# A change to a kernel

A Trainium2 kernel in Tile. Each change is traced through the code before it is run; then its result is given, and at the end why.

## The inputs

From the reference program:

~~~python
D_MODEL = 1024
BATCH = 1
SEQ = 1024
DEPTH = 4
N_MIXERS = 3
EPS = 1e-6
N_A = (DEPTH + 2) // 3
N_B = (DEPTH + 1) // 3
N_C = DEPTH // 3
HG_HEADS = 8
HG_DK = D_MODEL // HG_HEADS
HG_DV = D_MODEL // HG_HEADS
HG_CHUNK = 64
HG_IN = 4 * D_MODEL
SW_HEADS = 16
SW_KV_HEADS = 4
SW_GROUP = SW_HEADS // SW_KV_HEADS
SW_DH = 64
SW_WINDOW = 128
SW_BLOCK = 128
SW_QW = SW_HEADS * SW_DH
SW_KVW = SW_KV_HEADS * SW_DH
SW_IN = 2 * SW_QW + 2 * SW_KVW
ROPE_THETA = 10000.0
POS_OFFSET_MAX = 4096
GD_QK_HEADS = 8
GD_V_HEADS = 16
GD_DK = 128
GD_DV = 128
GD_CONV = 4
GD_CHUNK = 64
GD_QKW = GD_QK_HEADS * GD_DK
GD_VW = GD_V_HEADS * GD_DV
GD_QKV = 2 * GD_QKW + GD_VW
GD_IN = GD_QKV + GD_VW + 2 * GD_V_HEADS
kernel_name = 'hybrid_hgrn2_swa_sink_gdn_interleaved'
~~~

The reference program's inputs, by name, type and shape:

~~~text
x: float32 [1, 1024, 1024]
c: float32 [1, 1024]
positions: int32 [1, 1024]
hgrn_lb: float32 [4, 1024]
ada_w: float32 [4, 1024, 3072]
ada_b: float32 [4, 3072]
norm_g: float32 [4, 1024]
hg_in_w: float32 [2, 1024, 4096]
hg_out_w: float32 [2, 1024, 1024]
hg_onorm: float32 [2, 128]
sw_in_w: float32 [1, 1024, 2560]
sw_out_w: float32 [1, 1024, 1024]
sw_qnorm: float32 [1, 64]
sw_knorm: float32 [1, 64]
sw_sinks: float32 [1, 16]
gd_in_w: float32 [1, 1024, 6176]
gd_out_w: float32 [1, 2048, 1024]
gd_conv_w: float32 [1, 4, 4096]
gd_a_log: float32 [1, 16]
gd_dt_bias: float32 [1, 16]
gd_onorm: float32 [1, 128]
~~~

## The kernel

This version passes the check below. Parts that the changes do not touch are left out, as marked.

~~~python
import math
from contextlib import ExitStack, nullcontext
import numpy as np
import concourse.bass as bass
import concourse.tile as tile
from concourse import mybir
from concourse.masks import make_identity
from concourse._compat import with_exitstack
F32 = mybir.dt.float32
F32R = mybir.dt.float32r
BF16 = mybir.dt.bfloat16
I32 = mybir.dt.int32
U8 = mybir.dt.uint8
AF = mybir.ActivationFunctionType
ALU = mybir.AluOpType
AX = mybir.AxisListType
PSUM = bass.MemoryType.PSUM
P = 128
T = 1024
D = 1024
KT = D // P
HT = 512
NC = HT // P
EPS = 1e-6
RSQRT_MAGIC = float(0x5F3759DF)
RAW, WB = 3, 4
NB = {"n_acc": 1, "n_sq": 2}
GB = {"k": 5, "q": 4, "kt": 4, "v": 4, "tmp": 2, "tb": 4, "of": 2, "f256": 4, "ot": 1}
SB = {"q": 2, "tmp": 4, "qhi": 2, "pth": 2, "sm": 2, "zs": 2, "of": 3}
EO, EW, EV = 60, 150, 300
PRH, PRS, PR = 150, 200, (150, 150)
# ... lines 32 to 38 stand in the diff
        pass
def chain(*gs):
    for g in gs:
        yield from g
def take(g, n):
    for _ in range(n):
        c = next(g, None)
        if c is None:
            return
        yield c
def weave(tc, *streams):
    live = [[g, tot, b, e - b, b, pr] for g, tot, b, e, pr in streams]
    while live:
        s = min(live, key=lambda x: x[4])
        if s[5]:
            with tc.high_priority(offset=s[5]):
                c = next(s[0], None)
        else:
            c = next(s[0], None)
        if c is None:
# ... lines 59 to 61 left out
class Trunk:
    def __init__(self, ctx, tc, ins):
        self.ctx, self.tc, self.nc, self.ins = ctx, tc, tc.nc, ins
        pool = lambda name, bufs=1, **k: ctx.enter_context(tc.tile_pool(name=name, bufs=bufs, **k))
        self.const = pool("const")
        self.big = pool("big")
        self.wp = pool("wp")
# ... lines 69 to 73 left out
        self.xd = self.dram.tile([D, T], F32, name="xd")
        self.od = [self.dram.tile([D * (1 + n), T], F32, name=f"od{n}") for n in range(2)]
        self.pd = self.dram.tile([D, T], F32, name="pd")
        self.zd = self.dram.tile([2 * D, T], F32, name="zd")
        self.hhi, self.hlo = [None, None], [None, None]
        self.x = [None, None]
        self.oo, self.pre, self.last, self.parts = {}, {}, iter(()), 0
        self.piece = self.hold = None
    def hslot(self, name):
        return self.big.tile([P, KT, HT], F32R, name=name, tag="h", bufs=4)
    def xslot(self, name, dt=F32):
        return self.big.tile([P, KT, HT], dt, name=name, tag="x", bufs=2)
    def open_x(self, hf):
        self.x[hf] = self.xslot(f"x{hf}")
    def early(self, g, pe=0):
        self.pw, self.pe = EW, pe
        with self.tc.high_priority(offset=EO):
            drain(g)
        self.pw = self.pe = 0
# ... lines 93 to 95 left out
    def spill_x(self, hf):
        sl = slice(hf * HT, (hf + 1) * HT)
        self.nc.sync.dma_start(self.xd.rearrange("(k p) t -> p k t", p=P)[:, :, sl], self.x[hf])
    def fill_x(self, hf):
        sl = slice(hf * HT, (hf + 1) * HT)
# ... lines 101 to 104 left out
    def tied(self, mms):
        with self.burst():
            first = mms[0]()
            with self.tc.issue_after(first.ins):
                for m in mms[1:]:
                    m()
    def apart(self, mms):
        with self.tc.issue_after(self.mm.ins):
            self.tied(mms)
    def psum(self, tag, name, bufs):
        return self.ps.tile([P, HT], F32, name=name, tag=tag, bufs=bufs)
    def proj_ps(self, name):
        self.np_ = (self.np_ + 1) % self.pb
        return self.psum("ta" if self.np_ == 2 else "proj", name, 1 if self.np_ == 2 else 2)
# ... lines 119 to 128 left out
    def load_w(self, src, scale=None, pool=None):
        nc, pool = self.nc, pool or self.wp
        shape = list(src.shape)
        raw = self.wp.tile([P, HT], F32, name="w_raw", tag="raw", bufs=RAW)
        hi = pool.tile([P, HT], F32R, name="w_hi", tag="whi", bufs=WB)
        lo = pool.tile([P, HT], F32R, name="w_lo", tag="wlo", bufs=WB)
        raw, hi, lo = (x[:, :math.prod(shape[1:])] for x in (raw, hi, lo))
        if len(shape) == 3:
            raw, hi, lo = (x.rearrange("p (a b) -> p a b", a=shape[1]) for x in (raw, hi, lo))
        with self.tc.high_priority(offset=self.pw):
            nc.sync.dma_start(raw, src)
            if scale is None:
                nc.scalar.copy(hi, raw)
# ... lines 142 to 152 left out
    def load_wide(self, w, c0, pool):
        return [self.load_w(w[:, k, c0:c0 + HT], None, (None, pool)[k % 2]) for k in range(KT)]
    def preload(self, w, cols):
        w = w.rearrange("(k p) n -> p k n", p=P)
        self.pre.update((c0, self.load_cols(w, c0)) for c0 in cols)
# ... lines 158 to 162 left out
    def setup(self, tmp):
        nc, const, ins = self.nc, self.const, self.ins
# ... lines 165 to 170 left out
        nc.sync.dma_start(rows[0:32, :], ins["norm_g"].rearrange("l (k p) -> (l k) p", p=P))
        nc.sync.dma_start(rows[32:64, :], ins["hgrn_lb"].rearrange("l (k p) -> (l k) p", p=P))
        nc.sync.dma_start(rows[64:72, :], ins["c"].rearrange("o (k p) -> (o k) p", p=P))
        nc.sync.dma_start(rows[72:74, :], ins["hg_onorm"])
        nc.sync.dma_start(rows[74:75, :], ins["gd_onorm"])
        brows = tmp.tile([96, P], F32, name="brows")
        nc.sync.dma_start(brows, ins["ada_b"].rearrange("l (k p) -> (l k) p", p=P))
        self.par = const.tile([P, 96], F32, name="par")
        pt = self.psum("tr", "par_ps", 1)
# ... lines 180 to 184 left out
        self.cT = self.par[:, 64:72]
# ... lines 186 to 209 left out
    def conv_taps(self, sp):
        nc = self.nc
        rows = sp.tile([P, P], F32, name="taps_in")
        nc.sync.dma_start(rows, self.ins["gd_conv_w"][0].rearrange("j (c p) -> (j c) p", p=P))
        pt = self.psum("tr", "taps_ps", 1)
        nc.tensor.transpose(pt[:, :P], rows, self.ident)
        self.taps = self.const.tile([P, P], F32, name="taps")
        nc.vector.tensor_copy(self.taps, pt[:, :P])
    def level_masks(self):
        nc, const = self.nc, self.const
        si, ti, a, b = (self.np.tile([P, P], I32, name=f"lm{n}") for n in range(4))
        nc.gpsimd.iota(si, pattern=[[0, P]], base=0, channel_multiplier=1)
        nc.gpsimd.iota(ti, pattern=[[0, NC], [1, 32]], base=0, channel_multiplier=0)
        nc.vector.tensor_scalar(si, si, 31, None, ALU.bitwise_and)
        lmask = const.tile([P, 7 * 64], U8, name="lmask")
        self.eye32 = const.tile([P, P], F32, name="eye32")
        nc.vector.tensor_tensor(a, ti, si, ALU.subtract)
        nc.vector.tensor_scalar(self.eye32, a, 0, None, ALU.is_equal)
        self.lmask, o = {}, 0
        for l, nb in ((0, 2), (1, 4), (3, 4)):
            j = 1 << l
            nc.vector.tensor_scalar(a, si, l, None, ALU.logical_shift_right)
            nc.vector.tensor_scalar(b, ti, l, None, ALU.logical_shift_right)
            nc.vector.tensor_tensor(a, b, a, ALU.subtract)
            for n in range(1, nb):
                w = P * (nb - n) // nb
                m = lmask[:, o:o + w].rearrange("p (q b j) -> p q b j", b=nb - n, j=j)
# ... lines 237 to 252 stand in the diff
                pt = self.proj_ps("x_ps")
                for k in range(4):
# ... lines 255 to 261 stand in the diff
        nc = self.nc
        o = out.rearrange("o t d -> (o t) d")
        for g in range(2):
            xs = self.hslot("x_out").bitcast(F32)
            for c in range(NC):
                t0 = (hf * NC + c) * P
                xo = xs[:, c, :]
                pt = self.proj_ps("xo_ps")
                for k in range(4):
                    nc.tensor.transpose(pt[:, k * P:(k + 1) * P], self.x[hf][:, 4 * g + k, c * P:(c + 1) * P], self.ident)
                (nc.scalar.copy if c % 2 else nc.vector.tensor_copy)(xo, pt)
                nc.sync.dma_start(o[t0:t0 + P, g * HT:(g + 1) * HT], xo)
    def rope_tables(self, sp):
        nc, ins = self.nc, self.ins
        tmp = lambda name: sp.tile([P, 8, 32], F32, name="rope_" + name)
        pi = sp.tile([8, P], I32, name="pos_i", tag="pos_i", bufs=1)
        pf = sp.tile([8, P], F32, name="pos_f", tag="pos_f", bufs=1)
        nc.sync.dma_start(pi, ins["positions"].rearrange("o (n p) -> (o n) p", p=P))
        nc.vector.tensor_copy(pf, pi)
        pt = self.psum("tr", "pos_ps", 1)
        nc.tensor.transpose(pt[:, :8], pf, self.ident[:8, :8])
        pos = sp.tile([P, 8], F32, name="pos", tag="pos", bufs=1)
        nc.vector.tensor_copy(pos, pt[:, :8])
        invf = sp.tile([P, 32], F32, name="invf", tag="invf", bufs=1)
# ... lines 286 to 291 left out
        big = 12582912.0
# ... lines 293 to 302 left out
        nc.vector.tensor_scalar(cs, ang, math.pi / 2, None, ALU.add)
        nc.vector.scalar_tensor_tensor(cs, n_, -2 * math.pi, cs, ALU.mult, ALU.add)
        nc.vector.tensor_scalar(cs, cs, lim, -lim, ALU.min, ALU.max)
        nc.vector.tensor_scalar(ang, ang, lim, -lim, ALU.min, ALU.max)
        nc.scalar.activation(ang, ang, AF.Sin)
        nc.scalar.activation(cs, cs, AF.Sin)
        self.rope = []
        for nm, sc in (("sw_qnorm", 0.125), ("sw_knorm", 1.0)):
            g = sp.tile([P, 64], F32, name="g_" + nm, tag="g_" + nm, bufs=1)
            nc.sync.dma_start(g, ins[nm].to_broadcast([P, 64]))
            if sc != 1.0:
                nc.vector.tensor_scalar(g, g, sc, None, ALU.mult)
            cs_ = sp.tile([P, 1024], F32, name="cg_" + nm)
            cg, sg = (cs_[:, a * 512:(a + 1) * 512].rearrange("p (a b) -> p a b", a=8) for a in range(2))
            gb = g.rearrange("p (a b) -> p a b", a=2)
            for a in range(2):
                o = slice(a * 32, a * 32 + 32)
                gg = lambda b: gb[:, b:b + 1, :].to_broadcast([P, 8, 32])
                nc.vector.tensor_tensor(cg[:, :, o], cs, gg(a), ALU.mult)
                nc.vector.tensor_tensor(sg[:, :, o], ang, gg(1 - a), ALU.mult)
# ... lines 323 to 346 stand in the diff
            self.nc.vector.tensor_scalar(acc, w, c, None, ALU.mult)
        else:
            self.nc.vector.scalar_tensor_tensor(acc, w, c, acc, ALU.mult, ALU.add)
    def ada(self, i, parts):
        nc = self.nc
        w = self.ins["ada_w"][i].rearrange("(k p) n -> p k n", p=P)
        p0, p1 = parts[0], parts[-1] + 1
        red = self.adap.tile([P, 3, 16], F32, name="ada_red", tag="red", bufs=1)[:, :p1 - p0]
        for part in parts:
            acc = self.adap.tile([P, HT], F32, name="ada_acc", tag="acc", bufs=1)
            for k in range(KT):
                wt = self.wp.tile([P, HT], F32, name="ada_w", tag="raw", bufs=RAW)
                nc.sync.dma_start(wt, w[:, k, part * HT:(part + 1) * HT])
                self.ada_step(acc, wt, k)
                yield 1
            at = self.wp.tile([P, HT], F32, name="ada_t", tag="raw", bufs=RAW)
            nc.vector.transpose(at, acc)
            nc.vector.tensor_reduce(red[:, part - p0, :], at.rearrange("p (j r) -> p j r", r=32), AX.X, ALU.add)
            if part == parts[-1]:
                pm = self.psum("tr", "ada_ps", 1)[:, :16 * (p1 - p0)]
                nc.tensor.matmul(pm, self.eye32, red.rearrange("p a j -> p (a j)"), start=True, stop=True)
                pv = pm.rearrange("p (a m) -> p a m", m=4)
                for m in range(4):
                    ms = slice(m * 32, (m + 1) * 32)
# ... lines 371 to 374 left out
    def ada_cols(self, i, part, acc):
        nc = self.nc
        pm = self.psum("tr", "ada_ps", 1)
        for j in range(4):
            nc.tensor.matmul(pm[:, j:j + 1], acc[:, j * P:(j + 1) * P], self.ones[:acc.shape[0], 0:1], start=True, stop=True)
        c0 = part * 4
        nc.vector.tensor_tensor(self.mod[:, i, c0:c0 + 4], pm[:, 0:4], self.adab[:, i * 24 + c0:i * 24 + c0 + 4], ALU.add)
        if part in (2, 3):
            self.scales(i, c0 - 8, 4)
# ... lines 384 to 390 left out
    def norm_stats(self, hf, ssq=None):
        nc = self.nc
        x = self.x[hf]
        tmp = lambda name: self.np.tile([P, HT], F32, name=name, tag=name, bufs=NB[name])
        ms = self.sm.tile([P, NC], F32, name="n_ms", tag="n_ms", bufs=2)
        if ssq is None:
            acc = tmp("n_acc")
            for k in range(KT):
                if k == 0:
                    nc.scalar.activation(acc, x[:, k, :], AF.Square)
                else:
                    sq = tmp("n_sq")
                    nc.scalar.activation(sq, x[:, k, :], AF.Square)
                    nc.vector.tensor_tensor(acc, acc, sq, ALU.add)
            pc = self.psum("tr", "n_ps", 1)
            for c in range(NC):
                nc.tensor.matmul(pc[:, c:c + 1], acc[:, c * P:(c + 1) * P], self.ones[:, 0:1], start=True, stop=True)
            ssq = pc[:, 0:NC]
        nc.vector.tensor_scalar(ms, ssq, 1.0 / D, EPS, ALU.mult, ALU.add)
        r = self.rsqrt(ms, NC, "n")
        dg = tmp("n_sq").rearrange("p (c t) -> p c t", c=NC)
        nc.vector.tensor_tensor(dg, self.ident[:, None, :].to_broadcast([P, NC, P]), r[:, :, None].to_broadcast([P, NC, P]), ALU.mult)
        rb = self.psum("o", "n_rb", 1)
        nc.tensor.matmul(rb, self.ones, dg.rearrange("p c t -> p (c t)"), start=True, stop=True)
        return rb
    def norm_apply(self, i, hf, rb):
        nc = self.nc
        x = self.x[hf]
        self.hhi[hf], self.hlo[hf] = self.hslot("hhi"), self.hslot("hlo")
        hhi, hlo = self.hhi[hf], self.hlo[hf]
        for k in range(KT):
            t = self.psum("lev", "n_t", 2)
            G, S = self.gcol[:, i, k:k + 1], self.shift(i, k)
            nc.vector.scalar_tensor_tensor(t, x[:, k, :], G, rb, ALU.mult, ALU.mult)
            self.piece = nc.scalar.activation(hhi[:, k, :], t, AF.Identity, bias=S)
            nc.vector.scalar_tensor_tensor(hlo[:, k, :], t, S, hhi[:, k, :].bitcast(F32), ALU.add, ALU.subtract)
            yield 1
    def proj_fm(self, w, c0, evac, halves=(0, 1)):
        w = self.pre.pop(c0, None) or self.load_cols(w, c0)
        for hf in halves:
            ps = self.proj_ps("proj_ps")
            for k in range(KT):
                a = [x[:, k % 4, :] for x in w[k // 4]]
                self.mm3(ps, a, (self.hhi[hf][:, k, :], self.hlo[hf][:, k, :]), k == 0, k == KT - 1)
# ... lines 435 to 440 left out
    def rest(self, i, w_out, ks, os, hf, scale=None):
        ws = [[self.load_w(w_out[k * P:(k + 1) * P, a * HT:(a + 1) * HT], scale) for a in range(2)] for k in ks]
        for j in range(KT):
# ... lines 444 to 450 left out
    def gdn(self, i, side):
        nc, ins = self.nc, self.ins
        w_in = ins["gd_in_w"][0].rearrange("(k p) n -> p k n", p=P)
        st = ExitStack()
        gp = st.enter_context(self.tc.tile_pool(name="gdn", bufs=1, reuse_waits="tile"))
        U, H, C = 8, 16, 8
        bufs = GB
# ... lines 458 to 461 left out
        wab = gp.tile([P, 2 * KT, 64], F32R, name="gd_wab", tag="blk", bufs=1)[:, :KT, :]
        raw = self.wp.tile([P, HT], F32, name="w_raw", tag="raw", bufs=RAW)[:, :KT * 32].rearrange("p (k n) -> p k n", k=KT)
        nc.sync.dma_start(raw, w_in[:, :, 6144:6176])
        nc.scalar.copy(wab[:, :, 0:32], raw)
# ... lines 466 to 472 left out
        def decays():
            ab = tl("tmp")
            abT = gp.tile([P, T], F32, name="gd_abT", tag="blk", bufs=1)[:64]
            for hf in range(2):
                ps = self.proj_ps("ab_ps")[:64]
                with self.burst():
                    for k in range(KT):
                        nc.tensor.matmul(ps, wab[:, k, :], self.hhi[hf][:, k, :], start=k == 0, stop=False)
                        nc.tensor.matmul(ps, wab[:, k, :], self.hlo[hf][:, k, :], start=False, stop=k == KT - 1)
                nc.scalar.copy(abT[:, hf * HT:(hf + 1) * HT], ps)
            pt = self.psum("tr", "abt_ps", 1)
# ... lines 484 to 488 left out
            nc.scalar.copy(ab2, p4[:, 1])
# ... lines 490 to 494 left out
            nc.sync.dma_start(par[:, 0:16], ins["gd_a_log"].to_broadcast([P, H]))
            nc.sync.dma_start(par[:, 16:32], ins["gd_dt_bias"].to_broadcast([P, H]))
# ... lines 497 to 517 left out
            pd = self.psum("lev", "d_ps", 2)
# ... lines 519 to 526 left out
            pt = self.psum("tr", "dt_ps", 1)
# ... lines 528 to 535 left out
        def conv(dd, hf, ps, ct, out):
# ... lines 537 to 543 left out
            with self.tc.issue_after(self.hold.ins) if self.hold else nullcontext():
                nc.scalar.copy(xs[:, 3:], ps)
# ... lines 546 to 549 left out
            for j in (2, 1, 0):
                last = nc.vector.scalar_tensor_tensor(y, xs[:, j:j + HT], w(j), y, ALU.mult, ALU.add)
            self.piece = None
            with self.tc.issue_after(last.ins):
                drain(take(self.last, self.parts))
# ... lines 555 to 557 left out
        def trans(x, name):
            pt = self.psum("tr", name, 1)
            for c in range(NC):
                cs = slice(c * P, (c + 1) * P)
                nc.tensor.transpose(pt[:, cs], x[:, cs], self.ident)
            return pt
        def sumsq(dd, pt, c0):
            sq = tl("tb")
            for c in range(NC):
                cs = slice(c * P, (c + 1) * P)
                nc.scalar.activation(sq[:, cs], pt[:, cs], AF.Square, accum_out=dd["ms"][:, c0 + c:c0 + c + 1])
        def proj_kq(u, dd, halves=((0, 1),)):
# ... lines 570 to 572 left out
            def ev_k(hf, ps):
# ... lines 574 to 577 left out
                nc.scalar.copy(dd["kt"][hf], pt)
# ... lines 579 to 583 left out
            for hv in halves:
                yield from self.proj_fm(w_in, D + u * P, ev_k, hv)
# ... lines 586 to 596 left out
            hs = slice(2 * u * C, 2 * (u + 1) * C)
# ... lines 598 to 604 left out
        def proj_v(u, dd):
            for a in range(2):
                def ev(hf, ps):
# ... lines 608 to 611 left out
                    for c in range(NC):
                        cs = slice(c * P, (c + 1) * P)
                        nc.scalar.activation(v[:, cs], pt[:, cs], AF.Copy, scale=dd["ir"][:, hf * NC + c:hf * NC + c + 1])
                yield from self.proj_fm(w_in, 2 * D + (2 * u + a) * P, ev)
        def proj_z(u, dd, halves=(0, 1)):
            for a in range(2):
# ... lines 618 to 622 left out
                yield from self.proj_fm(w_in, 4 * D + (2 * u + a) * P, ev, halves)
        def inverse(u, dd):
# ... lines 625 to 630 left out
            for hf in range(2):
                k, q = dd["k"][hf], dd["q"][hf]
                pk = self.psum("lev", "kk_ps", 2)
                pq = self.psum("lev", "qk_ps", 2)
                for c in range(NC):
                    cs = slice(c * P, (c + 1) * P)
# ... lines 637 to 639 left out
                for a in range(2):
# ... lines 641 to 649 left out
                    for c in range(NC):
                        cs = slice(c * P, (c + 1) * P)
                        nc.vector.scalar_tensor_tensor(ut[:, cs], pk[:, cs], col(dd["gn"], a, hf * NC + c), e2[:, cs], ALU.mult, ALU.mult)
                    uv = ut.rearrange("p (c i) -> p c i", c=NC)
                    for b in range(4):
                        bs = slice(b * 32, b * 32 + 32)
# ... lines 656 to 667 left out
            for j in range(31):
                n, m = 31 - j, j // 2 + 1
                pr = prod[:, :n * m].rearrange("p (i m) -> p i m", i=n)
                nc.vector.tensor_tensor(pr, Av[:, j, j + 1:, None].to_broadcast([P, n, m]), Tv[:, j:j + 1, 0:m].to_broadcast([P, n, m]), ALU.mult)
                nc.vector.tensor_tensor(Tv[:, j + 1:, 0:m], Tv[:, j + 1:, 0:m], pr, ALU.add)
# ... lines 673 to 681 left out
            nc.scalar.copy(Tc.rearrange("p g (m s) -> p g s m", s=2), Tp)
# ... lines 683 to 685 left out
            R = [slice(b * 32, b * 32 + 32) for b in range(4)]
            lo, up = slice(0, 64), slice(64, 128)
            uv = uq[:, 0:4, :].rearrange("p g (c i) -> p (g c) i", c=NC)
            bank = lambda name, m: self.psum("lev", name, 2).rearrange("p (g m) -> p g m", m=m)
# ... lines 690 to 695 left out
            nc.scalar.copy(Z[R[1], :, 0:32], za[R[1]])
# ... lines 697 to 705 left out
            nc.scalar.copy(Z[R[1], :, 0:32], za[R[1]])
# ... lines 707 to 714 left out
            nc.scalar.copy(Z[up, 0:8], z[up])
# ... lines 716 to 720 left out
            nc.scalar.copy(uv[lo, 0:8, up], z[lo])
            nc.vector.tensor_copy(uv[lo, 8:16, up], z[up])
            yield 2200
        def finish(u, dd, hf, ot, ms):
# ... lines 725 to 732 left out
            for a in range(2):
# ... lines 734 to 737 left out
                dst = place(od, 2 * u + a, hf).rearrange("(b q) (d t) -> d q b t", b=4, d=4)
                for d in range(4):
                    nc.sync.dma_start(dst[d], ob[d * 32:(d + 1) * 32].rearrange("q (b t) -> q b t", b=4))
                yield 1
        def scan(u, dd):
            S = None
            f256 = lambda name: gp.tile([P, 256], F32, name="gd_" + name, tag="f256", bufs=bufs["f256"])
            hd = [slice(a * P, (a + 1) * P) for a in range(2)]
            for n in range(C):
# ... lines 747 to 750 left out
                cs = slice(c * P, (c + 1) * P)
                po = self.psum("o", "w_ps", 1)
                qse = None
                if S is not None:
                    pks = self.psum("s", "ks_ps", 1)
# ... lines 756 to 769 left out
                if n < C - 1:
                    pS = self.psum("ta", "S_ps", 1)
# ... lines 772 to 793 left out
        w_out, od, on = ins["gd_out_w"][0], self.od[1], self.par[:, 74:75]
        ds = [dict() for _ in range(U)]
        self.parts = 4
        self.early(chain(proj_kq(0, ds[0], ((0,),)), proj_z(1, ds[1], (0,)), proj_z(2, ds[2], (0,))), EV)
        drain(self.last)
        self.spill_x(1)
        decays()
        drain(proj_kq(0, ds[0], ((1,),)))
        weave(self.tc, (inverse(0, ds[0]), 34300, 0, 0.85, 100),
              (chain(proj_z(0, ds[0], (1,)), proj_v(0, ds[0]), proj_z(1, ds[1], (1,)), proj_kq(1, ds[1])), 62400, 0, 1, 0))
        self.pb = 2
        for u in range(U):
            cs = [proj_z(x, ds[x], hv) for x, *hv in ZL[u]]
            tot = 10400 * sum(len(z) - 1 for z in ZL[u])
            if u + 2 < U:
                cs.append(proj_kq(u + 2, ds[u + 2]))
                tot += 20800
            if u + 1 < U:
                cs.append(proj_v(u + 1, ds[u + 1]))
                tot += 20800
            st_ = [(scan(u, ds[u]), 18000, 0, 1, PR[0])]
            if u + 1 < U:
                st_.append((inverse(u + 1, ds[u + 1]), 34300, 0, 1, PR[1]))
            else:
                self.fill_x(0)
                cs += [self.out_load(od, 0, KT, 0, gp, "tmp", 2, (self.zd, "tb", bufs["tb"])), self.out_mm(i, w_out, 0, KT, 0, on), self.out_load(od, 0, KT, 1, gp, "tmp", 2, (self.zd, "tb", bufs["tb"]))]
                tot += 41600
            weave(self.tc, *st_, (chain(*cs), tot, 0, 1, 0), (take(side, NS[2]), NS[2], 0, 1, 0))
        drain(side)
        st.close()
        st = ExitStack()
        tp = st.enter_context(self.tc.tile_pool(name="gdo", bufs=1, reuse_waits="tile"))
        self.fill_x(1)
        yield chain(self.out_mm(i, w_out, 0, KT, 1, on), self.out_load(od, KT, KT, 0, tp, "o_in", 3, (self.zd, "o_z", 3)),
                    self.out_mm(i, w_out, KT, KT, 0, on), self.out_load(od, KT, KT, 1, tp, "o_in", 3, (self.zd, "o_z", 3)))
        yield self.out_mm(i, w_out, KT, KT, 1, on)
        st.close()
        self.pb = 3
    def hgrn2(self, i, side):
        j = i // 3
        w_in = self.ins["hg_in_w"][j].rearrange("(k p) n -> p k n", p=P)
        w_out, od, on = self.ins["hg_out_w"][j], self.od[0], self.par[:, 72 + j:73 + j]
# ... lines 836 to 839 left out
        bufs = {"X": 1, "q": 3, "f": 2, "kg": 3, "qf": 3, "tmp": 3, "zs": 4, "kht": 1, "k0": 2}
        def tl(tag, dt=F32):
            return mp.tile([P, HT], dt, name=f"hg_{tag}", tag=tag, bufs=bufs[tag])
        def proj(h, d, parts, halves=(0, 1)):
            def ev_q(hf, ps):
                sg = tl("tmp")
                nc.scalar.activation(sg, ps, AF.Sigmoid)
                d["q", hf] = mp.tile([P, NG, 48], F32, name="hg_q", tag="q", bufs=bufs["q"])
                gr = lambda x: x.rearrange("p (g t) -> p g t", g=NG)
                nc.vector.tensor_tensor(d["q", hf][:, :, :32], gr(ps), gr(sg), ALU.mult)
            def ev_f(hf, ps):
                f, kg, qf, k0 = tl("f"), tl("kg"), tl("qf"), tl("k0")
                nc.scalar.activation(f, ps, AF.Sigmoid)
                nc.scalar.activation(k0, ps, AF.Sigmoid, scale=-1.0)
                if i:
                    om, lb = self.omlb[:, h:h + 1], self.lb[:, h:h + 1]
                    nc.vector.tensor_scalar(f, f, om, lb, ALU.mult, ALU.add)
                    nc.vector.tensor_scalar(k0, k0, om, None, ALU.mult)
                f2, k2, g2 = (x.rearrange("p (n b) -> p n b", b=2) for x in (f, k0, kg))
                nc.scalar.copy(g2[:, :, 1], k2[:, :, 1])
                nc.vector.tensor_tensor(g2[:, :, 0], k2[:, :, 0], f2[:, :, 1], ALU.mult)
                q = d["q", hf]
                qv = q[:, :, :32].rearrange("p g (n b) -> p g n b", b=2)
                fv, wv = (x.rearrange("p (g n b) -> p g n b", g=NG, b=2) for x in (f, qf))
                nc.vector.tensor_tensor(q[:, :, 32:], qv[:, :, :, 1], fv[:, :, :, 1], ALU.mult)
                nc.vector.tensor_tensor(wv[:, :, :, 0], qv[:, :, :, 0], fv[:, :, :, 0], ALU.mult)
                nc.vector.tensor_tensor(wv[:, :, :, 1], q[:, :, 32:], fv[:, :, :, 0], ALU.mult)
                d["f", hf], d["kg", hf], d["qf", hf], d["k0", hf] = f, kg, qf, k0
            def ev_z(hf, ps):
                sg = tl("tmp")
                nc.scalar.activation(sg, ps, AF.Sigmoid)
                d["zs", hf] = tl("zs")
                nc.vector.tensor_tensor(d["zs", hf], ps, sg, ALU.mult)
            for p in parts:
                yield from self.proj_fm(w_in, "qfvz".index(p) * D + h * P, {"q": ev_q, "f": ev_f, "z": ev_z}[p], halves)
# ... lines 875 to 878 left out
        def proj_v(m):
            def ev(tt, ps):
                hf, c = divmod(tt, NC)
# ... lines 882 to 884 left out
                nc.scalar.copy(vs[hf][:, c, m * HT:m * HT + n], ps[:, :n])
                if m:
                    nc.scalar.copy(v7[hf][:, c, :], ps[:, n:])
            yield from self.proj_wide(self.load_wide(w_in, 2 * D + m * HT, mp), ev, range(2 * NC))
# ... lines 889 to 891 left out
        def gate():
            h, hf, z = pend.pop()
            rows = (slice(h * P, (h + 1) * P), slice(hf * HT, (hf + 1) * HT))
# ... lines 895 to 898 left out
        def mix(h, d, halves=(0, 1)):
            S = d.get("S")
            for hf in halves:
                q, f, kg, qf = (d[x, hf] for x in ("q", "f", "kg", "qf"))
# ... lines 903 to 906 left out
                def products(*xks):
                    pl = self.psum("lev", "lev_ps", 2)[:, :192 * len(xks)].rearrange("p (n t) -> p n t", t=192)
                    def mm(n, c, g):
                        (x, k), gs = xks[n], slice(g * 32, (g + 1) * 32)
# ... lines 911 to 916 left out
                for l in (1, 3, 5):
                    j = 1 << l
                    nq = HT // (4 * j)
                    qv, kv = (x.rearrange("p (n b j) -> p n b j", b=4, j=j) for x in (qf, kg))
# ... lines 921 to 925 left out
                    nc.scalar.copy(xv[:, :, 0:3, :], qv[:, :, 1:4, :])
# ... lines 927 to 941 left out
                    else:
                        for g in range(4):
                            gs = slice(g * 32, (g + 1) * 32)
                            nc.gpsimd.tensor_copy(at[gs, :, gs], A[gs].rearrange("p (c t) -> p c t", c=NC))
                        pl = self.psum("lev", "lev_ps", 2).rearrange("p (c b t) -> p c b t", c=NC, t=32)
                        def mm(c, k, g, x, b):
                            return nc.tensor.matmul(pl[g * 32:(g + 1) * 32, c, b], kg[:, c * P + k * 32:c * P + (k + 1) * 32], xv[:, c, x, :], start=True, stop=True)
                        self.tied([lambda c=c, m=m: mm(c, *m) for c in range(NC) for m in (
                            (0, 3, slice(6, 7), slice(3, 4)), (0, 0, slice(0, 4, 3), slice(1, 3)),
                            (1, 1, slice(1, 5, 3), slice(2, 4)), (2, 2, slice(2, 3), slice(3, 4)))])
                        for k, g, b0, b1 in ((0, 0, 1, 3), (1, 1, 2, 4), (2, 2, 3, 4), (0, 3, 3, 4)):
                            nc.scalar.copy(at[k * 32:(k + 1) * 32, :, b0 * 32:b1 * 32], pl[g * 32:(g + 1) * 32, :, b0:b1, :].rearrange("p c b t -> p c (b t)"))
# ... lines 954 to 965 left out
                pt = self.psum("tr", "kh_ps", 1)
                for c in range(NC):
                    cs = slice(c * P, (c + 1) * P)
# ... lines 969 to 971 left out
                nc.scalar.copy(kht, pt)
                po = self.psum("o", "o_ps", 1)
                ssq = mp.tile([P, NC], F32, name="hg_ssq", tag="hg_ssq", bufs=2)
                on = tl("tmp")
                for c in range(NC):
                    cs = slice(c * P, (c + 1) * P)
                    if S is not None:
                        nc.tensor.matmul(po[:, cs], qf[:, cs], S, start=True, stop=False)
                    nc.tensor.matmul(po[:, cs], at[:, c, :], v[:, c, :], start=S is None, stop=True)
                    yield 436
                    if not (hf == 1 and c == NC - 1):
                        pS = self.psum("s", "s_ps", 1)
# ... lines 984 to 995 left out
                if h < HA:
# ... lines 997 to 999 left out
                    dst = self.pd[h * P:(h + 1) * P, hf * HT:(hf + 1) * HT].rearrange("(b q) (a t) -> a q b t", b=4, a=4)
                    for a in range(4):
                        nc.sync.dma_start(dst[a], ob[a * 32:(a + 1) * 32].rearrange("q (b t) -> q b t", b=4))
                    pend.append((h, hf, d["zs", hf]))
                else:
                    nc.vector.tensor_tensor(on.rearrange("p (c t) -> p c t", c=NC), po.rearrange("p (c t) -> p c t", c=NC), r[:, :, None].to_broadcast([P, NC, P]), ALU.mult)
                    pt = self.psum("tr", "ot_ps", 1)
                    for c in range(NC):
                        cs = slice(c * P, (c + 1) * P)
                        nc.tensor.transpose(pt[:, cs], on[:, cs], self.ident)
                    yield 436
                    of = tl("tmp")
                    nc.vector.tensor_tensor(of, pt, d["zs", hf], ALU.mult)
                    ohi, olo = tl("f", F32R), tl("f", F32R)
                    nc.scalar.copy(ohi, of)
                    nc.vector.tensor_tensor(olo, of, ohi.bitcast(F32), ALU.subtract)
                    d["o", hf] = (ohi, olo)
                d["S"] = S
                yield 1
        ds = [dict() for _ in range(H)]
        drain(self.last)
        gv = proj_v(0)
        self.early(chain(proj(0, ds[0], "qf", (0,)), take(gv, 16)))
        self.spill_x(1)
        drain(chain(gv, proj(0, ds[0], "qf", (1,))))
        for h in range(H - 1):
            ns = 18 if h == 0 else NS[0]
            gs = {0: [(0, "z")], 1: [], H - 2: [(h, "z"), (h + 1, "qfz")]}.get(h, [(h, "z")])
            if h < H - 2:
                gs.append((h + 1, "qfz" if h == 0 else "qf"))
            g, tot = chain(*[proj(x, ds[x], p) for x, p in gs]), 10400 * sum(len(p) for _, p in gs)
            if h == 1:
                g, tot = chain(g, proj_v(1)), tot + 41600
            weave(self.tc, (mix(h, ds[h]), 16000, 0, 1, PRH), (g, tot, 0, 1, 0), (take(side, ns), ns, 0, 1, 0))
        drain(side)
        for hf in range(2):
            self.fill_x(hf)
        for hf in range(2):
            a = self.out_mm(i, w_out, 0, HA, hf, on)
            if hf == 0:
                a = chain(self.out_load(od, 0, HA, 0, mp, "tmp", bufs["tmp"]), a, self.out_load(od, 0, HA, 1, mp, "tmp", bufs["tmp"]))
            weave(self.tc, (mix(H - 1, ds[H - 1], (hf,)), 9250, 0, SPH, PRH), (a, HA * 5200, 0, 1, 0))
            yield self.rest(i, w_out, range(HA, H), [ds[h]["o", hf] for h in range(HA, H)], hf, on)
        st.close()
    def proj_tm(self, ws, evac, tps=range(4)):
        for tp in tps:
            ps = self.proj_ps("projt_ps")
            for t2 in range(2):
                tt = 2 * tp + t2
                hf, ts = tt // 4, slice((tt % 4) * P, (tt % 4 + 1) * P)
                for k in range(KT):
                    w = ws[k // 2]
                    self.mm3(ps[:, t2 * 256:(t2 + 1) * 256], (self.hhi[hf][:, k, ts], self.hlo[hf][:, k, ts]),
                             (w[0][:, k % 2, :], w[1][:, k % 2, :]), k == 0, k == KT - 1)
# ... lines 1054 to 1056 left out
    def proj_wide(self, ws, evac, tts):
        for tt in tts:
            ps = self.proj_ps("projw_ps")
            hf, ts = tt // 4, slice((tt % 4) * P, (tt % 4 + 1) * P)
            for k in range(KT):
                self.mm3(ps, (self.hhi[hf][:, k, ts], self.hlo[hf][:, k, ts]), ws[k], k == 0, k == KT - 1)
                if k % 2:
                    yield 1300
            evac(tt, ps)
    def out_load(self, od, k0, nk, hf, pool, tag, nb, gates=None):
        nc = self.nc
        sl = slice(hf * HT, (hf + 1) * HT)
        hi, lo = self.oo[k0, hf] = self.hslot("o_hi"), self.hslot("o_lo")
        for k in range(nk):
# ... lines 1071 to 1079 left out
            nc.scalar.copy(hi[:, k, :], t)
            nc.vector.tensor_tensor(lo[:, k, :], t, hi[:, k, :].bitcast(F32), ALU.subtract)
            yield 1
    def out_mm(self, i, w_out, k0, nk, hf, scale=None):
        hi, lo = self.oo[k0, hf]
        wo = w_out.rearrange("(k p) n -> p k n", p=P)[:, k0:k0 + nk, :]
        for j in range(KT):
# ... lines 1087 to 1094 left out
    def swa(self, i, side):
        nc, ins = self.nc, self.ins
        w_in = ins["sw_in_w"][0].rearrange("(k p) n -> p k n", p=P)
        st = ExitStack()
        sp = st.enter_context(self.tc.tile_pool(name="swa", bufs=1, reuse_waits="tile"))
        G = 4
        bufs = SB
        def tl(tag, dt=F32, n=HT):
            return sp.tile([P, n], dt, name=f"sw_{tag}", tag=tag, bufs=bufs[tag])
        tabs = [sp.tile([P, 1024], F32, name="rq"), tl("sm", n=1024)]
        for t, src in zip(tabs, self.rope):
            nc.sync.dma_start(t, src)
        (cgq, sgq), (cgk, sgk) = ([t[:, a * 512:(a + 1) * 512].rearrange("p (a b) -> p a b", a=8) for a in range(2)] for t in tabs)
        sink = sp.tile([P, 16], F32, name="sink", tag="sink", bufs=1)
        nc.sync.dma_start(sink, ins["sw_sinks"].to_broadcast([P, 16]))
        band, identb = sp.tile([P, 256], BF16, name="band"), sp.tile([P, P], BF16, name="identb")
# ... lines 1111 to 1117 left out
        k3 = sp.tile([P, T], F32R, name="kst3")
        kst = [k012[:, g, :] for g in range(3)] + [k3]
        v = sp.tile([P, 8, 256], F32, name="v")
        qls = [sp.tile([P, HT], F32R, name=f"sw_qlo{n}") for n in range(2)]
        for t in qls:
            nc.gpsimd.memset(t[64:].bitcast(F32), 0.0)
        def rotate(tp, ps, cg, sg, out=None):
# ... lines 1125 to 1128 left out
            nc.vector.tensor_tensor(a4, p4, bc(cg, slice(0, 64)), ALU.mult)
            nc.vector.tensor_tensor(b4[:, :, :, 0:32], p4[:, :, :, 32:64], bc(sg, slice(0, 32)), ALU.mult)
            nc.vector.tensor_tensor(b4[:, :, :, 32:64], p4[:, :, :, 0:32], bc(sg, slice(32, 64)), ALU.mult)
# ... lines 1132 to 1139 left out
        def ev_k(tp, ps):
            if tp % 2 == 0:
                ks["ms"] = sp.tile([P, 16], F32, name="k_ms", tag="k_ms", bufs=1)
# ... lines 1143 to 1147 left out
            r = self.rsqrt(ks["ms"], 16, "q", sp)
            for n in range(2):
                kr = ks[n].rearrange("p (a d) -> p a d", d=64)
                nc.vector.tensor_tensor(kr, kr, r[:, n * 8:n * 8 + 8, None].to_broadcast([P, 8, 64]), ALU.mult)
                for t2 in range(2):
                    pt = self.psum("tr", "kt_ps", 1)
# ... lines 1154 to 1156 left out
                    ts = slice(t0 * P, (t0 + 1) * P)
                    p4 = pt.rearrange("p (h t) -> p h t", h=4)
                    for dst, src in ((k012[:, :3, ts], p4[:64, :3]), (k3[:, ts], p4[:64, 3])):
                        nc.scalar.copy(dst[:64], src)
                        nc.vector.tensor_tensor(dst[64:], src, dst[:64].bitcast(F32), ALU.subtract)
        def ev_v(tp, ps):
            v2 = slice(2 * tp, 2 * tp + 2)
            p3 = ps.rearrange("p (t n) -> p t n", t=2)
            nc.scalar.copy(v[:, v2, :], p3)
        def proj_q(g, d, tps=range(4)):
            def ev_q(tp, ps):
                hf = tp // 2
                if tp % 2 == 0:
                    d["q"][hf] = tl("q", n=4 * 256)
                    d["ms"] = sp.tile([P, 16], F32, name="q_ms", tag="q_ms", bufs=2)
                sumsq(ps, d["ms"][:, (tp % 2) * 8:(tp % 2) * 8 + 8])
                rotate(tp, ps, cgq, sgq, d["q"][hf][:, (tp % 2) * HT:(tp % 2 + 1) * HT])
                if tp % 2 == 1:
                    nc.vector.tensor_scalar(d["ms"], d["ms"], 1.0 / 64, EPS, ALU.mult, ALU.add)
                    d["rq"][hf] = self.rsqrt(d["ms"], 16, "q", sp)
# ... lines 1177 to 1187 left out
        def mix(g, d, halves=(0, 1)):
            vg = v[:, :, g * 64:(g + 1) * 64]
            sk = sink[:, 4 * g:4 * g + 4]
            for n in range(4 * halves[0], 4 * halves[-1] + 4):
                hf, nn = n // 4, n % 4
                k0 = P if n == 0 else 0
                kb = slice((n - 1) * P + k0, (n + 1) * P)
                nk = 256 - k0
                pt = self.psum("tr", "qt_ps", 1)
# ... lines 1197 to 1201 left out
                nc.scalar.copy(qhi[:64], pt[:64])
                nc.scalar.copy(qhi[64:], pt[:64])
                nc.vector.tensor_tensor(qlo[:64], pt[:64], qhi[:64].bitcast(F32), ALU.subtract)
                rq = d["rq"][hf][:, nn * 4:nn * 4 + 4]
                st_ = sp.tile([P, 4, 4], F32, name="sw_st", tag="sw_st", bufs=3)
                m, es, den, nm = (st_[:, x, :] for x in range(4))
                pss = []
                for hp in range(2):
                    ps = self.psum("lev", "s_ps", 2).rearrange("p (h k) -> p h k", h=2)
                    pss.append(ps)
                    for h2 in range(2):
                        hs = slice((2 * hp + h2) * P, (2 * hp + h2 + 1) * P)
# ... lines 1214 to 1231 left out
                po = self.psum("o", "pv_ps", 1)[:, :256].rearrange("p (m t) -> p m t", m=2)
                nkb, p4s = nk // P, []
                for b in range(nkb):
                    pt = self.psum("s", "pt_ps", 1)
# ... lines 1236 to 1239 left out
                    nc.scalar.copy(ph, pt)
                    p4s.append(ph.rearrange("p (m a t) -> p m a t", m=2, a=2))
# ... lines 1242 to 1244 left out
                cs = slice(nn * P, (nn + 1) * P)
# ... lines 1246 to 1248 left out
                if nn == 3 and g == G - 1:
                    ohi, olo = tl("of", F32R, 2 * HT), tl("of", F32R, 2 * HT)
                    flat = of.rearrange("p m t -> p (m t)")
                    nc.scalar.copy(ohi, flat)
                    nc.vector.tensor_tensor(olo, flat, ohi.bitcast(F32), ALU.subtract)
                    d["o", hf] = [(ohi[:, m * HT:(m + 1) * HT], olo[:, m * HT:(m + 1) * HT]) for m in range(2)]
                elif nn == 3:
# ... lines 1256 to 1260 left out
        ds = [dict(q=[None, None], zs=[None, None], rq=[None, None]) for _ in range(G)]
        drain(self.last)
        self.early(chain(proj_v(0), proj_q(0, ds[0], (0, 1))))
        self.spill_x(1)
        drain(proj_v(1))
        drain(self.proj_tm(self.load_tm(w_in, 1024), ev_k))
        drain(chain(proj_z(0, ds[0]), proj_q(0, ds[0], (2, 3))))
        w_out, od = ins["sw_out_w"][0], self.od[0]
        for g in range(G - 1):
            weave(self.tc, (mix(g, ds[g]), 28000, 0, 1, PRS), (chain(proj_q(g + 1, ds[g + 1]), proj_z(g + 1, ds[g + 1])), 42000, 0, 1, 0), (take(side, NS[1]), NS[1], 0, 1, 0))
        drain(side)
        KA = 2 * (G - 1)
        for hf in range(2):
            self.fill_x(hf)
        for hf in range(2):
            a = self.out_mm(i, w_out, 0, KA, hf)
            if hf == 0:
                a = chain(self.out_load(od, 0, KA, 0, sp, "tmp", SB["tmp"]), a, self.out_load(od, 0, KA, 1, sp, "tmp", SB["tmp"]))
            weave(self.tc, (mix(G - 1, ds[G - 1], (hf,)), 14000, 0, SPS, PRS), (a, KA * 5200, 0, 1, 0))
            yield self.rest(i, w_out, range(KA, KT), ds[G - 1]["o", hf], hf)
        st.close()
@with_exitstack
def trunk(ctx: ExitStack, tc: tile.TileContext, x, c, positions, hgrn_lb, ada_w, ada_b, norm_g,
          hg_in_w, hg_out_w, hg_onorm, sw_in_w, sw_out_w, sw_qnorm, sw_knorm, sw_sinks,
          gd_in_w, gd_out_w, gd_conv_w, gd_a_log, gd_dt_bias, gd_onorm, out, layers=(0, 1, 2, 3)):
    ins = dict(x=x, c=c, positions=positions, hgrn_lb=hgrn_lb, ada_w=ada_w, ada_b=ada_b, norm_g=norm_g,
               hg_in_w=hg_in_w, hg_out_w=hg_out_w, hg_onorm=hg_onorm, sw_in_w=sw_in_w, sw_out_w=sw_out_w,
               sw_qnorm=sw_qnorm, sw_knorm=sw_knorm, sw_sinks=sw_sinks, gd_in_w=gd_in_w, gd_out_w=gd_out_w,
               gd_conv_w=gd_conv_w, gd_a_log=gd_a_log, gd_dt_bias=gd_dt_bias, gd_onorm=gd_onorm)
    k = Trunk(ctx, tc, ins)
# ... lines 1291 to 1308 stand in the diff
        nxt = layers[n + 1] if n + 1 < len(layers) else None
        side = iter(())
        if n == 0:
            side = k.ada(i, (4, 5))
        if nxt is not None:
            side = chain(side, k.ada(nxt, (0, 1, 2)), k.ada(nxt, (3, 4, 5)))
        body = (k.hgrn2, k.swa, k.gdn)[i % 3](i, side)
        for hf, t in enumerate(body):
            drain(t)
            if nxt is None:
                k.store_x(out, hf)
            else:
                if hf == 0:
                    k.open_norm()
                a = k.norm_apply(nxt, hf, k.norm_stats(hf))
                if hf == 0:
                    drain(a)
                    k.spill_x(0)
                else:
                    k.last = a
                    k.nst.close()
_INS = ["x", "c", "positions", "hgrn_lb", "ada_w", "ada_b", "norm_g", "hg_in_w", "hg_out_w", "hg_onorm", "sw_in_w",
# ... lines 1331 to 1333 left out
def kernel(**inputs):
# ... lines 1335 to 1341 left out
    for name in _INS:
        a = _np.ascontiguousarray(inputs[name])
        arrays[f"in_{name}_dram"] = a
        args.append(nc.dram_tensor(f"in_{name}_dram", a.shape, _mybir.dt.from_np(a.dtype), kind="ExternalInput").ap())
    for n, (shape, dtype) in enumerate(_OUTS):
        dt = _mybir.dt.from_np(_np.dtype(dtype))
        args.append(nc.dram_tensor(f"out_{n}_dram", shape, dt, kind="ExternalOutput").ap())
# ... lines 1349 to 1352 left out
~~~

## The check

Each version is built for the chip and then run in the instruction-level simulator with its race detector on. The run must end, and the outputs must be finite and agree with the reference within bounds. A version can fail by a data race, a semaphore race, a deadlock, NaN or inf, wrong values, a read of memory that it has not written, or a refusal by the build. The simulator fills memory that was never written with NaN and refuses most reads of bytes that still belong to an earlier tile. Tile gives a tile its slot at its first write; tiles of one tag take their slots in the order in which the code first writes them, while other ready work may be reordered; a deadlock over slots is found when the kernel is built. The race detector takes semaphore waits and drains, with what follows from them, as order. Queue order serves between TensorE's matmuls and transposes, except in the row-tile case below; on another engine it does not order a compute instruction's write after an earlier compute instruction's read, whatever the distance. It also counts as data races, when nothing orders them, two engines on one PSUM bank and 32-partition quadrant, reads included; two matmuls from different row tiles of one tiling mode into one bank and quadrant; and two Pool instructions in which different Q7 cores both read or both write the same 16 partitions, the cores being counted from each operand's start partition. A wait on an engine's compute instruction covers its earlier compute instructions. Most reads of SBUF or PSUM bytes last written under another tensor's name are refused, padding included.

## Change 1, to the kernel above

~~~diff
--- before.py
+++ after.py
@@ -32,7 +32,6 @@
 SPH, SPS = 0.2, 0.4
 BURST = 4000
 NS = 8, 16, 10
-AO = ((2, True), (0, True), 0, D, (3, True), (1, True))
 ZL = ((2, 1), (3, 0)), ((3, 1), (4, 0)), ((4, 1), (5, 0)), ((5, 1), (6, 0)), ((6, 1),), ((7, 0),), ((7, 1),), ()
 def drain(g):
     for _ in g:
@@ -237,16 +236,21 @@
                 nc.vector.tensor_scalar(m, a.rearrange("p (q b j) -> p q b j", b=nb, j=j)[:, :, n:, :], n, None, ALU.is_equal)
                 self.lmask[l, n] = m
                 o += w
-    def load_x(self, sp, hf):
+    def fetch_x(self, sp, hf):
+        x = self.ins["x"].rearrange("o t d -> (o t) d")
+        xts = []
+        for c in range(NC):
+            xts.append(sp.tile([P, D], F32, name="x_in", tag="x_in", bufs=2 * NC))
+            self.nc.sync.dma_start(xts[c], x[(hf * NC + c) * P:(hf * NC + c + 1) * P, :])
+        return xts
+    def load_x(self, sp, hf, xts):
         nc = self.nc
-        x = self.ins["x"].rearrange("o t d -> (o t) d")
         self.open_x(hf)
         ssq = sp.tile([P, NC], F32, name=f"x_ssq{hf}")
         n = 0
         for c in range(NC):
-            tt, ts = hf * NC + c, slice(c * P, (c + 1) * P)
-            xt = sp.tile([P, D], F32, name="x_in", tag="x_in", bufs=3)
-            nc.sync.dma_start(xt, x[tt * P:(tt + 1) * P, :])
+            ts = slice(c * P, (c + 1) * P)
+            xt = xts[c]
             sq = sp.tile([P, D], F32, name="x_sq", tag="x_sq", bufs=1)
             nc.scalar.activation(sq, xt, AF.Square, accum_out=ssq[:, c:c + 1])
             for g in range(2):
@@ -255,7 +259,7 @@
                     nc.tensor.transpose(pt[:, k * P:(k + 1) * P], xt[:, (4 * g + k) * P:(4 * g + k + 1) * P], self.ident)
                 dst = self.x[hf][:, 4 * g:4 * g + 4, ts]
                 src = pt.rearrange("p (k t) -> p k t", k=4)
-                (nc.scalar.copy if n % 2 else nc.vector.tensor_copy)(dst, src)
+                (nc.scalar.copy if hf or n % 2 else nc.vector.tensor_copy)(dst, src)
                 n += 1
         return ssq
     def store_x(self, out, hf):
@@ -323,24 +327,32 @@
             nc.vector.tensor_scalar(sg[:, :, 0:32], sg[:, :, 0:32], -1.0, None, ALU.mult)
             self.rope.append(self.dram.tile([P, 1024], F32, name="rope_" + nm))
             nc.gpsimd.dma_start(self.rope[-1], cs_)
-    def ada_first(self, i, sp, steps):
+    def ada_load(self, i):
+        w = self.ins["ada_w"][i].rearrange("(k p) n -> p k n", p=P)
+        wks = {}
+        for part in (2, 0, 3, 1):
+            wk = wks[part] = self.hslot("ada_w0").bitcast(F32)
+            for g in range(2):
+                self.nc.sync.dma_start(wk[:, 4 * g:4 * g + 4, :], w[:, 4 * g:4 * g + 4, part * HT:(part + 1) * HT])
+        return wks
+    def ada_first(self, i, sp, wks):
         nc = self.nc
-        w = self.ins["ada_w"][i].rearrange("(k p) n -> p k n", p=P)
-        for part, pe in steps:
-            wk = self.hslot("ada_w0").bitcast(F32)
-            for g in range(2):
-                nc.sync.dma_start(wk[:, 4 * g:4 * g + 4, :], w[:, 4 * g:4 * g + 4, part * HT:(part + 1) * HT])
-            acc = sp.tile([P, HT], F32, name="ada_acc", tag="acc", bufs=2)
-            if pe:
-                pr = self.psum("lev", "ada_row", 2)
-                for k in range(KT):
-                    nc.tensor.matmul(pr[0:1, :], self.cT[:, k:k + 1], wk[:, k, :], start=k == 0, stop=k == KT - 1)
-                acc = acc[0:1, :]
-                nc.scalar.copy(acc, pr[0:1, :])
-            else:
-                for k in range(KT):
-                    self.ada_step(acc, wk[:, k, :], k)
-            self.ada_cols(i, part, acc)
+        acc = {part: sp.tile([P, HT], F32, name="ada_acc", tag=f"acc{part}") for part in wks}
+        def row(part):
+            pr = self.psum("lev", "ada_row", 2)
+            for k in range(KT):
+                nc.tensor.matmul(pr[0:1, :], self.cT[:, k:k + 1], wks[part][:, k, :], start=k == 0, stop=k == KT - 1)
+            nc.scalar.copy(acc[part][0:1, :], pr[0:1, :])
+            self.ada_cols(i, part, acc[part][0:1, :])
+        def steps(part):
+            for k in range(KT):
+                self.ada_step(acc[part], wks[part][:, k, :], k)
+        row(2)
+        steps(0)
+        row(3)
+        self.ada_cols(i, 0, acc[0])
+        steps(1)
+        self.ada_cols(i, 1, acc[1])
     def ada_step(self, acc, w, k):
         c = self.cT[:, k:k + 1]
         if k == 0:
@@ -1019,7 +1031,7 @@
         ds = [dict() for _ in range(H)]
         drain(self.last)
         gv = proj_v(0)
-        self.early(chain(proj(0, ds[0], "qf", (0,)), take(gv, 16)))
+        self.early(chain(proj(0, ds[0], "q", (0,)), take(gv, 16), proj(0, ds[0], "f", (0,))))
         self.spill_x(1)
         drain(chain(gv, proj(0, ds[0], "qf", (1,))))
         for h in range(H - 1):
@@ -1291,18 +1303,19 @@
     k.open_norm()
     with tc.tile_pool(name="start", bufs=1, reuse_waits="tile") as sp:
         k.setup(sp)
-        rb = k.norm_stats(0, k.load_x(sp, 0))
+        xts = k.fetch_x(sp, 0)
+        wks = k.ada_load(layers[0])
+        rb = k.norm_stats(0, k.load_x(sp, 0, xts))
+        k.ada_first(layers[0], sp, wks)
+        if layers[0] == 0:
+            k.preload(hg_in_w[0], (0,))
+        xts = k.fetch_x(sp, 1)
+        drain(k.norm_apply(layers[0], 0, rb))
+        k.spill_x(0)
+        k.last = k.norm_apply(layers[0], 1, k.norm_stats(1, k.load_x(sp, 1, xts)))
+        drain(k.last)
+        k.conv_taps(sp)
         k.rope_tables(sp)
-        for x in AO:
-            if isinstance(x, tuple):
-                k.ada_first(layers[0], sp, [x])
-            elif layers[0] == 0:
-                k.preload(hg_in_w[0], (x,))
-        drain(k.norm_apply(layers[0], 0, rb))
-        k.last = k.norm_apply(layers[0], 1, k.norm_stats(1, k.load_x(sp, 1)))
-        drain(k.last)
-        k.spill_x(0)
-        k.conv_taps(sp)
     k.level_masks()
     k.nst.close()
     for n, i in enumerate(layers):
~~~

### Trace

1. Hunks in order.
 - `AO` removed.
 - `fetch_x` added: four `x_in` tiles of [128,1024] fp32, tag now 8 slots instead of 3. `load_x` takes them as `xts`.
 - The half-1 evacuation of `load_x` goes wholly to `nc.scalar.copy`.
 - `ada_load` writes four `ada_w0` tiles in tag `h` (4 slots). `ada_first` works from `wks`, with tags `acc0` to `acc3`.
 - `hgrn2`: `early` runs q, then 16 steps of `gv`, then f, where it ran q, f, then 16 steps of `gv`.
 - `trunk`: new order; the preload of column `D` is gone; `spill_x(0)`, `conv_taps` and `rope_tables` move.

2. `x_in`. Half 0 takes slots 0 to 3, half 1 slots 4 to 7. Could a fetch overwrite an unread tile? Eight tiles, eight slots, no reuse. `xt = xts[c]` reads [128,1024] written whole by its own DMA. Closed by `bufs=2 * NC` with `NC = 4`.

3. Space. `x_in` grows from 12 to 32 KiB, `acc` from 4 to 8 KiB, so 24 KiB more in the pool `start`. Printed large parts: `h` 64, `x` 32, `wp` 6+8+8 = 22 KiB, `start` about 32+4+8+8 KiB plus rope temporaries. The pools of lines 69 to 73 and the tiles of lines 286 to 302 are left out, so the total cannot be formed. The visible part is near 180 KiB, under the roughly 208 KiB the Trainium skill gives on its SBUF page.

4. Tag `h`. First writes: `ada_w0` for parts 2, 0, 3, 1 in slots 0 to 3, then hhi0, hlo0, hhi1, hlo1. These four take the slots that `row(2)`'s matmuls, `steps(0)`, `row(3)` and `steps(1)` free. Does any of those four need an `h` tile that comes later? They need `cT`, `wks`, `acc`, constants such as `self.ones` and `self.adab`, and PSUM `lev` and `tr`, and no later `h` tile. No cycle here.

5. `ada_first` reads. `row(part)` writes `acc[part][0:1, :]` and `ada_cols` reads that row alone, with `self.ones[:acc.shape[0], 0:1]` at one partition. `steps` writes all 128 rows, k=0 by `tensor_scalar` without reading `acc`. All four parts reach `mod[:, i, c0:c0 + 4]`: columns 8-11, 12-15, 0-3, 4-7. `norm_apply` comes after all four. Nothing unwritten is read.

6. PSUM in `start`. `lev` carries `ada_row` twice, then the `n_t` tiles; `tr` carries the `ada_ps` tiles, each read by one `tensor_tensor`; `o` carries rb of half 0, used up by `drain(k.norm_apply(layers[0], 0, rb))` before `norm_stats(1, ...)` writes its own. The orders are consistent.

7. `spill_x(0)` now precedes `open_x(1)`. Tag `x` has two slots, and x0 and x1 take one each. The DMA reads x0 after `load_x` wrote it. `k.last` is drained in `trunk` before layer 0, so `drain(self.last)` in that layer's `hgrn2` yields nothing, as an exhausted generator should.

8. Preload. Only column 0 is loaded: `self.pre = {0: ...}`. `proj_fm` for q pops it. For f, `"qfvz".index("f") * D` = 1024, `self.pre.pop(c0, None)` gives None, and `self.load_cols(w, c0)` runs inside the generator, at the moment f starts.

9. Question: which weight slots are free when f starts? `gv = proj_v(0)` runs `self.load_wide(w_in, 2 * D + m * HT, mp)` before its first matmul. The load is `[self.load_w(w[:, k, c0:c0 + HT], None, (None, pool)[k % 2]) for k in range(KT)]`: k = 0, 2, 4, 6 pass None, which `pool or self.wp` turns into `self.wp`; k = 1, 3, 5, 7 use `mp`. So four `w_hi` tiles go to tag `whi` of `wp` and four `w_lo` tiles to `wlo`, each with `bufs=WB`, and `WB` is 4. q's two tiles leave after q's matmuls, then `gv` holds all four slots of both tags.

10. How long are they held? `proj_wide` runs `for tt in tts` with `range(2 * NC)`, 8 trips. Each trip passes all eight `ws[k]` to `mm3` and yields at odd k, four yields. `take(gv, 16)` stops at the last yield of tt=3, before its `evac`. Trips tt = 4 to 7 read every one of the eight pairs again, and they are traced in `drain(chain(gv, ...))`, after `early` returns. The last reader of the four `wp` pairs is in tt=7.

11. f begins between tt=3 and tt=4. Its weights are `w[k // 4]`, two entries of [128,4,128], that is two `whi` and two `wlo` tiles. The body of `load_cols` is left out; `preload` and `proj_fm` call it with no pool argument, and `load_w` without a pool uses `self.wp`. On that reading f's first `w_hi` is the next writer of `whi` after `gv`'s four, and must wait for a release that needs tt=7's matmuls.

12. Can the scheduler escape by running tt = 4 to 7 ahead of f? Their operands are ready: `hhi[1]` was drained in `trunk`. PSUM decides. `proj_ps` cycles `np_` through three values, `pb` being 3 by `self.np_ + 1) % self.pb` and the later `self.pb = 3` (the initial value is left out, but the same cycle serves layer 0), giving tags `proj`, `proj`, `ta`. In code order the tiles are q, v0, v1, v2, v3, f, v4, v5, v6, v7. f and v6 stand three apart, so they share a tag. Tiles of one tag are first written in code order, so v6 cannot be written before f's PSUM tile.

13. The cycle: f's first matmul needs f's `w_hi`; that needs a `whi` slot; the slot needs v7's (and v6's) matmuls; v6's first write needs f's first matmul. If `pb` were 2, both v4 and v5 would share f's tag order and the cycle would be the same.

14. Does the old order show the same ring? There q and f both popped preloaded weights, f's matmuls came before `load_wide`, and after the pause `chain(gv, proj(...))` finished `gv` before any `load_cols`. No weight load fell between tt=3 and tt=7. The removed preload of `D` was what kept f's weights ahead of `gv`'s. A larger preload is no longer present to break the ring.

15. Weighing. Everything in `start` closes on the printed lines, except the space total, which looks adequate. The moved f projection asks for weight slots that a half-run generator holds, and `gv`'s release stands behind f in PSUM tag order. This does not depend on timing, so a slot deadlock found when the kernel is built is the expected first failure. The remaining doubt is the unseen `load_cols`, which might draw from another pool, and the space sum.

Verdict before the run: it deadlocks (chance of passing: 9 in 100).

### Result

The version deadlocked.

~~~text
DeadlockException: Deadlock detected!
Tile w_hi_767 (needed by I-770, InstTensorCopy from kernel.py::140) is waiting for a slot of tag 'whi' of pool 'wp' (bufs=4); all of that tag's slots are held by w_hi_615, w_hi_627, w_hi_639, w_hi_651.
Tile w_raw_927 (needed by I-930, InstDMACopy from kernel.py::138) is waiting for a slot of tag 'raw' of pool 'wp' (bufs=3); all of that tag's slots are held by w_raw_766, w_raw_772, w_raw_921.
Tile x0_5667 (needed by I-5668, InstDMACopy from kernel.py::101) is waiting for a slot of tag 'x' of pool 'big' (bufs=2); all of that tag's slots are held by hg_v_687, hg_v_841.
If the tiles on a line above must be live at the same time, raise bufs= for their tag or give some of them another tag.
  line 1362, in kernel: with _tile.TileContext(nc) as tc:
~~~

## Trying a fix

Steps 9 to 13 found this ring: `w_hi_767` is f's first weight tile, and `w_hi_615`, `w_hi_627`, `w_hi_639`, `w_hi_651` are the four `whi` tiles of the half-run `gv`. The waits of `w_raw_927` and `x0_5667` follow from it. f must load after `gv` ends.

~~~diff
--- before.py
+++ after.py
@@ -1032,7 +1032,7 @@
         drain(self.last)
         gv = proj_v(0)
-        self.early(chain(proj(0, ds[0], "q", (0,)), take(gv, 16), proj(0, ds[0], "f", (0,))))
+        self.early(chain(proj(0, ds[0], "q", (0,)), take(gv, 16)))
         self.spill_x(1)
-        drain(chain(gv, proj(0, ds[0], "qf", (1,))))
+        drain(chain(gv, proj(0, ds[0], "f", (0,)), proj(0, ds[0], "qf", (1,))))
         for h in range(H - 1):
             ns = 18 if h == 0 else NS[0]
~~~

No weight load now falls between tt=3 and tt=7, so the four `whi` slots come free before f asks for two. The order q, v, f stays, `ev_f` still finds the q tile of half 0, and both halves are ready before the first `mix`. No tile or byte is added. What remains is a fault later in the kernel or in the reordered start that the deadlock hid; the printed lines show none. Chance of passing: 86 in 100.

The patched version passed the check.

The pass confirms that loading f's weights after `gv` has finished removes the ring and that the check finds no other fault behind it; it proves no PSUM edge, and the patched version was not run on a chip. The sentence "f must load after `gv` ends" was too strict: a load of f before `load_wide`, with f's matmuls ahead of `gv`'s as in the kernel above, also avoids the ring. The patch removes the cyclic wait itself. It gives up f's half-0 projection inside `early`, with its raised priority. A larger `WB` might also serve, untested and with the space total open.

## Why change 1 failed

The rule, from the stated slot order and the message: of a tag's slots, at least one must come free without its release depending, through any chain of waits, on the tile that waits for a slot of that tag. Here the chain passes through the first-write order of a second tag: f's matmuls need the waiting tile, and `gv`'s later PSUM tiles come after f's.

Before the change, `early` ran `proj(0, ds[0], "qf", (0,))` ahead of `take(gv, 16)`. f's weights waited for nothing of gv's, and gv's `whi` and `wlo` tiles of `wp` waited for the matmuls of q and f.

On a chip. The build stops while the instructions are being ordered, so no program exists and nothing reaches a chip.

The trace in hindsight. Steps 9 to 13 decided it, and the message's tag and four holders agree with steps 9 and 10. Step 14 is false where it says "The removed preload of `D` was what kept f's weights ahead of `gv`'s". The old order, q and f before `take(gv, 16)`, would have put f's load ahead of `load_wide` even without that preload. Step 14's last sentence, that a larger preload would break the ring, is false too. With the preload kept and f moved, f's two tiles would leave `gv` only two of four slots, and a ring would remain (not run). Step 11 rested on the unseen body of `load_cols`; the message's tag `whi` of pool `wp` supports it. Step 3's open space total is settled by the patched version, which keeps the same `start` pool. The PSUM edge of step 12 rests on the printed `proj_ps` and the stated slot order, with the initial `pb` left out; the message does not name it.

To carry over. When a projection is moved behind a paused generator, count, for each tag that the moved code needs, the slots that generator still holds, and check whether its remaining trips can run before the moved code's first writes, PSUM included.
